# A change to a kernel

A Trainium2 kernel in Tile. Each change is traced through the code before it is run; then its result is given, and at the end why.

## The inputs

From the reference program:

~~~python
D_MODEL = 1024
BATCH = 1
SEQ = 512
DEPTH = 2
CHUNK = 64
EPS = 1e-6
CONV_W = 4
N_BRANCH = 4
BR_WIDTH = D_MODEL // 2
RG_BLOCKS = 8
RG_BLOCK = BR_WIDTH // RG_BLOCKS
RG_C = 8.0
SSD_HEAD_DIM = 64
SSD_HEADS = BR_WIDTH // SSD_HEAD_DIM
SSD_GROUPS = 2
SSD_HPG = SSD_HEADS // SSD_GROUPS
SSD_STATE = 128
SSD_XBC = BR_WIDTH + 2 * SSD_GROUPS * SSD_STATE
ML_HEADS = 4
ML_HEAD_DIM = BR_WIDTH // ML_HEADS
RET_HEADS = 4
RET_QK_DIM = 64
RET_V_DIM = BR_WIDTH // RET_HEADS
ROPE_BASE = 10000.0
IN_WIDTHS = (
    BR_WIDTH, BR_WIDTH,
    SSD_XBC, BR_WIDTH, SSD_HEADS,
    BR_WIDTH, BR_WIDTH, BR_WIDTH, BR_WIDTH, BR_WIDTH,
    ML_HEADS, ML_HEADS,
    RET_HEADS * RET_QK_DIM, RET_HEADS * RET_QK_DIM,
    BR_WIDTH, BR_WIDTH,
    N_BRANCH * D_MODEL,
)
W_IN = sum(IN_WIDTHS)
SPLIT_POINTS = tuple(int(v) for v in np.cumsum(IN_WIDTHS)[:-1])
kernel_name = 'hybrid_rglru_ssd_mlstm_retention_encoder'
_first_inputs = setup_inputs
_narrow_inputs = setup_inputs
~~~

The reference program's inputs, by name, type and shape:

~~~text
x: float32 [1, 512, 1024]
norm_g: float32 [2, 1024]
w_in: float32 [2, 1024, 10768]
a_conv_w: float32 [2, 4, 512]
a_conv_b: float32 [2, 512]
a_gate_a_w: float32 [2, 8, 64, 64]
a_gate_a_b: float32 [2, 512]
a_gate_x_w: float32 [2, 8, 64, 64]
a_gate_x_b: float32 [2, 512]
a_lambda: float32 [2, 512]
b_conv_w: float32 [2, 4, 1024]
b_conv_b: float32 [2, 1024]
b_dt_bias: float32 [2, 8]
b_a_log: float32 [2, 8]
b_d_skip: float32 [2, 8]
b_norm_g: float32 [2, 512]
c_i_bias: float32 [2, 4]
c_f_bias: float32 [2, 4]
c_norm_g: float32 [2, 512]
d_norm_g: float32 [2, 512]
w_branch: float32 [2, 4, 512, 1024]
w_out: float32 [2, 1024, 1024]
final_norm_g: float32 [1024]
~~~

## The kernel

This version passes the check below.

~~~python
import math
from contextlib import ExitStack
import concourse.bass as bass
import concourse.tile as tile
from concourse import mybir
from concourse._compat import with_exitstack
F32 = mybir.dt.float32
F32R = mybir.dt.float32r
AF = mybir.ActivationFunctionType
ALU = mybir.AluOpType
AX = mybir.AxisListType
L = 2
S = 512
D = 1024
P = 128
NT = S // P
W = 512
EPS = 1e-6
KT = D // P
OFF = {}
_o = 0
for _n, _w in (("ax", 512), ("az", 512), ("xbc", 1024), ("bz", 512), ("dt", 8),
               ("cq", 512), ("ck", 512), ("cv", 512), ("co", 512), ("cz", 512),
               ("ci", 4), ("cf", 4), ("dq", 256), ("dk", 256), ("dv", 512),
               ("dz", 512), ("g", 4096)):
    OFF[_n] = _o
    _o += _w
BLOCKS = (
    [("cv", 1)]
    + [("ax", b) for b in range(2)]
    + [("xbc", b) for b in range(4)]
    + [("bz", b) for b in range(2)]
    + [("cq", b) for b in range(2)]
    + [("ck", b) for b in range(2)]
    + [("az", b) for b in range(2)]
)
def plan():
    u = []
    def proj(name, b, w=256):
        for h in range(2):
            u.append(("in", OFF[name] + 256 * b, h))
    def merge(n):
        for b in range(4):
            proj("g", 4 * n + b)
            u.append(("br", n, 256 * b))
    def two(*names):
        for name in names:
            for b in range(2):
                proj(name, b)
    for name, b in BLOCKS:
        proj(name, b)
    merge(0)
    merge(1)
    proj("dq", 0)
    proj("dk", 0)
    two("dv", "co", "cz", "dz")
    merge(2)
    merge(3)
    for b in range(4):
        for h in range(2):
            u.append(("out", 256 * b, h))
    return u
PLAN = plan()
NU = len(PLAN)
WARM = 13
C_ID, C_TRI, C_MID, C_NEG, C_DE, C_CD, C_KD, C_N = (
    0, 128, 256, 384, 512, 516, 518, 522)
D_DM, D_DS, D_COS, D_SIN, D_N = 0, 512, 768, 1024, 1280
(G_NORM, G_ACW, G_ACB, G_ABA, G_ABX, G_LAM, G_BCW, G_BCB, G_BN, G_CN, G_DN, G_N) = (
    0, 8, 24, 28, 32, 36, 40, 72, 80, 84, 88, 92)
@with_exitstack
def body(ctx, tc, x_in, wu, wz, ag, pp, br, fg, cst, cstd, out, xs, rows):
    nc = tc.nc
    mm, V, A, G = nc.tensor.matmul, nc.vector, nc.scalar, nc.gpsimd
    cp = ctx.enter_context(tc.tile_pool(name="cp", bufs=1))
    lp = ctx.enter_context(tc.tile_pool(name="lp", bufs=1))
    wp = ctx.enter_context(tc.tile_pool(name="wp", bufs=1))
    hp = ctx.enter_context(tc.tile_pool(name="hp", bufs=1))
    sp = ctx.enter_context(tc.tile_pool(name="sp", bufs=1))
    pm = ctx.enter_context(tc.tile_pool(name="pm", bufs=4, space=bass.MemoryType.PSUM))
    px = ctx.enter_context(tc.tile_pool(name="px", bufs=8 - 4, space=bass.MemoryType.PSUM))
    NH = 36
    NTR = 10
    NTM = 5
    uid = [0]
    def nm(s):
        uid[0] += 1
        return f"{s}_{uid[0]}"
    def heap(name, shape=(P, 512), dt=F32):
        return hp.tile(list(shape), dt, name=nm(name), tag="h", bufs=NH)
    def tran(name, shape=(P, 512), dt=F32):
        return hp.tile(list(shape), dt, name=nm(name), tag="t", bufs=NTR)
    def tmain(name, shape=(P, 512), dt=F32):
        return hp.tile(list(shape), dt, name=nm(name), tag="tm", bufs=NTM)
    def small(name, shape, bufs=2):
        return sp.tile(list(shape), F32, name=nm(name), tag=name, bufs=bufs)
    def psm(shape=(P, 512)):
        return pm.tile(list(shape), F32, name=nm("pm"), tag="pm")
    def psx(shape=(P, 512)):
        return px.tile(list(shape), F32, name=nm("px"), tag="px")
    def bc(ap, n):
        return ap.unsqueeze(len(ap.shape)).to_broadcast(list(ap.shape) + [n])
    def bc1(ap, n):
        sh = list(ap.shape)
        return ap.unsqueeze(1).to_broadcast([sh[0], n] + sh[1:])
    c = cp.tile([P, C_N], F32, name="cst_sb")
    ident = c[:, C_ID:C_ID + P]
    tri = c[:, C_TRI:C_TRI + P]
    mid = c[:, C_MID:C_MID + P]
    neg = c[:, C_NEG:C_NEG + P]
    prm = [cp.tile([P, G_N], F32, name=f"pp{l}") for l in range(L)]
    brd = [cp.tile([P, 32], F32, name=f"br{l}") for l in range(L)]
    xt = {}
    def load(dst, src):
        tc.keep_in_program_order(nc.sync.dma_start(dst, src))
    def load_x(src, t, h):
        xt[t, h] = heap("x")
        load(xt[t, h], src[t * P:(t + 1) * P, h * 512:(h + 1) * 512])
    ones = cp.tile([P, P], F32, name="ones")
    mhalf = cp.tile([P, 4], F32, name="mhalf")
    phalf = cp.tile([P, 1], F32, name="phalf")
    ptiny = cp.tile([P, 1], F32, name="ptiny")
    pscale = cp.tile([P, 1], F32, name="pscale")
    cd = cp.tile([P, D_N], F32, name="cstd_sb")
    with tc.high_priority():
        load_x(x_in, 0, 0)
        load(ident, cst[:, C_ID:C_ID + P])
        load_x(x_in, 0, 1)
        load(prm[0], pp[0])
        V.memset(ones, 1.0)
        G.memset(mhalf, -0.5)
        warm = psx([P, P])
        for _ in range(WARM):
            mm(warm, ones, ones, start=True, stop=True)
    def late_loads():
        load(brd[0], br[0:1, :].to_broadcast([P, 32]))
        load(c[:, P:], cst[:, P:])
        load(cd, cstd)
        for l in range(1, L):
            load(prm[l], pp[l])
            load(brd[l], br[l:l + 1, :].to_broadcast([P, 32]))
        G.memset(phalf, 0.5)
        G.memset(ptiny, 1e-17)
        G.memset(pscale, 20.0 * math.log(2.0))
    class Stream:
        def __init__(self):
            self.nxt = 0
            self.ready = {}
        def load(self):
            i = self.nxt
            self.nxt += 1
            l, r = divmod(i, NU + 2)
            with tc.high_priority():
                if r < 2:
                    n = 4 * 272
                    src = wz[l, r]
                else:
                    n = 1024
                    src = wu[l * NU + r - 2]
                raw = wp.tile([P, n], F32, name=nm("wr"), tag="wr", bufs=3)
                load(raw, src)
                hi = wp.tile([P, n], F32R, name=nm("wh"), tag="wh", bufs=4)
                lo = wp.tile([P, n], F32R, name=nm("wl"), tag="wl", bufs=4)
                A.copy(hi, raw)
                V.tensor_tensor(lo, raw, hi.bitcast(F32), ALU.subtract)
            self.ready[i] = (hi, lo)
        def get(self, i):
            while self.nxt < min(i + 5, L * (NU + 2)):
                self.load()
            return self.ready.pop(i)
    ws = Stream()
    upos = [0]
    def take(n):
        r = [ws.get(upos[0] + j) for j in range(n)]
        upos[0] += n
        return r
    jobs = []
    credit = [0.0]
    def pump(us):
        credit[0] = min(credit[0] + us, 6.0)
        while jobs and credit[0] > 0:
            try:
                credit[0] -= next(jobs[0][0]) / jobs[0][1]
            except StopIteration:
                jobs.pop(0)
    def drain(job):
        while any(j[0] is job for j in jobs):
            for _ in jobs[0][0]:
                pass
            jobs.pop(0)
    def start(job, rate):
        jobs.append((job, rate))
        return job
    def mm3(ps, lh, ll, rh, rl, first, last):
        mm(ps, lh, rh, start=first, stop=False)
        mm(ps, lh, rl, start=False, stop=False)
        mm(ps, ll, rh, start=False, stop=last)
    def proj_T(acts, consume, nu=2):
        us = take(nu)
        for ct in range(2):
            ps = psm()
            n = 4 * nu
            for j in range(n):
                hi, lo = us[j // 4]
                o = (j % 4) * 256 + ct * P
                mm3(ps, hi[:, o:o + P], lo[:, o:o + P], acts[j][0], acts[j][1],
                    j == 0, j == n - 1)
            consume(ct, ps)
            pump(0.65 * n)
    def proj_N(acts, consume, w=256):
        us = take(2)
        for t in range(NT):
            ps = psm()
            for j in range(8):
                hi, lo = us[j // 4]
                o = (j % 4) * w
                s = slice(t * P, (t + 1) * P)
                mm3(ps[:, :w], acts[j][0][:, s], acts[j][1][:, s],
                    hi[:, o:o + w], lo[:, o:o + w], j == 0, j == 7)
            consume(t, ps)
            pump(2.6)
    def split(hi, lo, src, scale):
        A.activation(hi, src, AF.Copy, scale=scale)
        V.scalar_tensor_tensor(lo, src, scale, hi.bitcast(F32), ALU.mult, ALU.subtract)
    def pair(name):
        return heap(name + "h", dt=F32R), heap(name + "l", dt=F32R)
    def rsqrt(dst, src, mul, n):
        V.tensor_scalar(dst, src, mul, EPS, ALU.mult, ALU.add)
        G.tensor_tensor(dst, dst, mhalf[:, :n], ALU.pow)
    def transpose4(src, w=P):
        ps = psx()
        for j in range(4):
            nc.tensor.transpose(ps[:, j * P:(j + 1) * P], src[:, j * P:(j + 1) * P], ident)
        return ps
    def softplus(dst, v, shape):
        m = small("spm", shape)
        e = small("spe", shape)
        w2 = small("spw", shape)
        V.scalar_tensor_tensor(m, v, -1.0, v, ALU.mult, ALU.max)
        A.activation(e, m, AF.Exp, scale=-1.0)
        V.tensor_scalar(m, e, 2.0, None, ALU.add)
        V.reciprocal(m, m)
        V.tensor_tensor(e, e, m, ALU.mult)
        V.tensor_tensor(w2, e, e, ALU.mult)
        V.tensor_scalar(m, w2, 1.0 / 17, None, ALU.mult)
        for k in (15, 13, 11, 9, 7, 5, 3):
            V.scalar_tensor_tensor(m, m, 1.0 / k, w2, ALU.add, ALU.mult)
        V.scalar_tensor_tensor(m, m, 1.0, e, ALU.add, ALU.mult)
        V.tensor_scalar(e, v, 0.0, None, ALU.max)
        V.scalar_tensor_tensor(dst, m, 2.0, e, ALU.mult, ALU.add)
    def gate2(dst, z):
        A.activation(dst, z, AF.Tanh, scale=0.5)
        V.scalar_tensor_tensor(dst, dst, 1.0, z, ALU.add, ALU.mult)
    ssq = {}
    def square_sum(l, t, col, ap):
        junk = tran("sq")
        A.activation(junk[:, :ap.shape[1]], ap, AF.Square, accum_out=ssq[l][:, t, col:col + 1])
    def partial_sum(l, t):
        v = small("xp", [P, 1], 4)
        V.tensor_reduce(v, ssq[l][:, t, 0:3], AX.X, ALU.add)
        V.tensor_scalar(v, v, 1.0 / D, EPS, ALU.mult, ALU.add)
        return v
    def rstd_of(l, t, part):
        r = small("xr", [P, 1], 4)
        V.tensor_scalar(r, ssq[l][:, t, 3:4], 1.0 / D, part, ALU.mult, ALU.add)
        G.tensor_tensor(r, r, mhalf[:, :1], ALU.pow)
        return r
    def norm_scale(l, t, part):
        r = rstd_of(l, t, part)
        xn = [tmain("xn") for _ in range(2)]
        if l == 0:
            dg = small("dg", [P, P], 2)
            V.tensor_scalar(dg, ident, r, None, ALU.mult)
            return xn, [xt[t, h] for h in range(2)], dg
        for h in range(2):
            V.tensor_scalar(xn[h], xt[t, h], r, None, ALU.mult)
        return xn, xn, None
    def norm_turn(l, t, xs_, hn):
        xn, src, dg = xs_
        for h in range(2):
            ps = psx()
            for j in range(4):
                s = slice(j * P, (j + 1) * P)
                if dg is None:
                    nc.tensor.transpose(ps[:, s], src[h][:, s], ident)
                else:
                    mm(ps[:, s], src[h][:, s], dg, start=True, stop=True)
            o = (slice(None), slice(4 * h, 4 * h + 4), slice(t * P, (t + 1) * P))
            g = prm[l][:, G_NORM + 4 * h:G_NORM + 4 * h + 4]
            V.tensor_tensor(xn[h].rearrange("p (k s) -> p k s", k=4),
                            ps.rearrange("p (k s) -> p k s", k=4), bc(g, P), ALU.mult)
            v = xn[h].rearrange("p (k s) -> p k s", k=4)
            A.copy(hn[0][o], v)
            V.tensor_tensor(hn[1][o], v, hn[0].bitcast(F32)[o], ALU.subtract)
    def new_hn():
        return [hp.tile([P, KT, S], F32R, name=nm("hn"), tag=f"hn{j}", bufs=1) for j in range(2)]
    def load_gates(l):
        r = []
        for j in range(2):
            t = tran("agw")
            nc.scalar.dma_start(t, ag[l, :, 512 * j:512 * j + 512])
            r.append([hp.tile([P, 512], F32R, name=nm("ag"), tag="ag", bufs=4) for _ in range(2)])
            A.copy(r[j][0], t)
            V.tensor_tensor(r[j][1], t, r[j][0].bitcast(F32), ALU.subtract)
        return r
    def conv(ps, p, cw, cb):
        acc = heap("cv")
        A.activation(acc, ps, AF.Identity, scale=p[:, cw + 3:cw + 4], bias=p[:, cb:cb + 1])
        for k in range(1, 4):
            V.scalar_tensor_tensor(acc[:, k:], ps[:, :S - k], p[:, cw + 3 - k:cw + 4 - k],
                                   acc[:, k:], ALU.mult, ALU.add)
        return acc
    def branch_a(l, xcs, agt, ksp, km2):
        p = prm[l]
        rs, es, xs_ = [], [], []
        for ct in range(4):
            xh, xl = tran("xh", dt=F32R), tran("xl", dt=F32R)
            A.copy(xh, xcs[ct])
            V.tensor_tensor(xl, xcs[ct], xh.bitcast(F32), ALU.subtract)
            xs_.append((xh, xl))
            yield 0.6
        for ct in range(4):
            xc = xcs[ct]
            for j, gb in ((1, G_ABX), (0, G_ABA)):
                ps = psx()
                o = slice(ct * P, (ct + 1) * P)
                mm3(ps, agt[j][0][:, o], agt[j][1][:, o], xs_[ct][0], xs_[ct][1], True, True)
                sg = heap("sg") if j == 0 else tran("sg")
                A.activation(sg, ps, AF.Sigmoid, bias=p[:, gb + ct:gb + ct + 1])
                if j == 1:
                    V.tensor_tensor(xc, xc, sg, ALU.mult)
                else:
                    rs.append(sg)
            yield 1.0
        for ct in range(4):
            e = heap("eA")
            A.activation(e, rs[ct], AF.Exp, scale=km2[:, ct:ct + 1])
            A.activation(rs[ct], rs[ct], AF.Tanh, scale=ksp[:, ct:ct + 1])
            A.activation(e, e, AF.Identity, scale=0.5, bias=phalf)
            es.append(e)
            yield 1.0
        qs = [heap("qA") for _ in range(4)]
        with tc.high_priority():
            for ct in range(4):
                A.activation(qs[ct], rs[ct], AF.Ln, scale=2.0 ** 40, bias=ptiny)
        yield 1.0
        for ct in range(4):
            A.activation(qs[ct], qs[ct], AF.Exp, scale=-0.5, bias=pscale)
        yield 1.0
        for ct in range(4):
            xc, t, q, e = xcs[ct], rs[ct], qs[ct], es[ct]
            d, s = tran("dA"), tran("sA")
            V.tensor_tensor(s, t, q, ALU.mult)
            V.scalar_tensor_tensor(d, t, 1.0, e, ALU.add, ALU.mult)
            V.scalar_tensor_tensor(e, d, 2.0, e, ALU.subtract, ALU.mult)
            A.activation(d, s, AF.Square)
            yield 1.2
            V.tensor_tensor(xc, xc, e, ALU.mult)
            V.tensor_tensor(d, t, d, ALU.subtract)
            V.tensor_tensor(d, d, q, ALU.mult)
            V.scalar_tensor_tensor(t, t, 1.0, e, ALU.subtract, ALU.mult)
            V.scalar_tensor_tensor(s, d, 0.5, s, ALU.mult, ALU.add)
            yield 1.2
            V.scalar_tensor_tensor(s, s, -2.0, xc, ALU.mult, ALU.mult)
            V.tensor_tensor_scan(xc, t, s, 0.0, ALU.mult, ALU.add)
            yield 1.2
    def layer(l, hn):
        p, b = prm[l], brd[l]
        sm = lp.tile([P, NT, 16], F32, name=nm("sm"), tag="sm", bufs=1)
        v1 = []
        for t in range(NT):
            v1.append(heap("v1", [P, 4, 129]))
            tc.keep_in_program_order(G.memset(v1[t][:, :, 128:129], 1.0))
        def use_v(blk):
            def f(t, ps):
                if blk == 0:
                    V.tensor_tensor(sm[:, t, :], ps[:, 256:272], b[:, 0:16], ALU.add)
                A.copy(v1[t][:, 2 * blk:2 * blk + 2, 0:128],
                       ps[:, 0:256].rearrange("p (h d) -> p h d", d=P))
            return f
        proj_N(hn, use_v(0), 272)
        proj_N(hn, use_v(1))
        agt = load_gates(l)
        half = lp.tile([P, 52], F32, name=nm("half"), tag="half", bufs=1)
        V.tensor_scalar(half[:, 0:40], p[:, G_BCW:G_BCW + 40], 0.5, None, ALU.mult)
        V.tensor_scalar(half[:, 40:44], p[:, G_BN:G_BN + 4], 0.5, None, ALU.mult)
        V.tensor_scalar(half[:, 44:48], p[:, G_CN:G_CN + 4], 0.25, None, ALU.mult)
        V.tensor_scalar(half[:, 48:52], p[:, G_DN:G_DN + 4], 0.5, None, ALU.mult)
        ksp = lp.tile([P, 4], F32, name=nm("ksp"), tag="ksp", bufs=1)
        nl = small("nl", [P, 4])
        V.tensor_scalar(nl, p[:, G_LAM:G_LAM + 4], -1.0, None, ALU.mult)
        softplus(ksp, nl, [P, 4])
        km2 = lp.tile([P, 4], F32, name=nm("km2"), tag="km2", bufs=1)
        V.tensor_scalar(km2, ksp, -8.0, None, ALU.mult)
        V.tensor_scalar(ksp, ksp, 4.0, None, ALU.mult)
        na = lp.tile([P, 8], F32, name=nm("na"), tag="na", bufs=1)
        A.activation(na, b[:, 16:24], AF.Exp)
        a = lp.tile([P, NT, 12], F32, name=nm("a"), tag="a", bufs=1)
        dt_ = lp.tile([P, NT, 12], F32, name=nm("dt"), tag="dt", bufs=1)
        V.tensor_scalar(sm[:, :, 8:12], sm[:, :, 8:12], -1.0, None, ALU.mult)
        softplus(dt_, sm[:, :, 0:12], [P, NT, 12])
        V.scalar_tensor_tensor(a[:, :, 0:8], dt_[:, :, 0:8], -1.0, bc1(na, NT), ALU.mult, ALU.mult)
        V.tensor_scalar(a[:, :, 8:12], dt_[:, :, 8:12], -1.0, None, ALU.mult)
        ps = psx([P, 3, NT, 12])
        mm(ps[:, 0], tri, a, start=True, stop=True)
        mm(ps[:, 1], ones, a, start=True, stop=True)
        mm(ps[:, 2], mid, a, start=True, stop=True)
        ea = lp.tile([P, 2, NT, 8], F32, name=nm("ea"), tag="ea", bufs=1)
        A.activation(ea, ps[:, 0:2, :, 0:8], AF.Exp)
        fcs = lp.tile([P, 2, NT, 4], F32, name=nm("fcs"), tag="fcs", bufs=1)
        V.tensor_copy(fcs, ps[:, 0:2, :, 8:12])
        am = lp.tile([P, NT, 12], F32, name=nm("am"), tag="am", bufs=1)
        V.tensor_copy(am[:, :, 0:8], ps[:, 2, :, 0:8])
        V.tensor_tensor(am[:, :, 8:12], sm[:, :, 12:16], ps[:, 2, :, 8:12], ALU.subtract)
        psf, psi = psx([4, 512]), psx([4, 512])
        for t in range(NT):
            s = slice(t * P, (t + 1) * P)
            nc.tensor.transpose(psf[:, s], a[:, t, 8:12], ident)
            nc.tensor.transpose(psi[:, s], sm[:, t, 12:16], ident)
        fT = tran("fT", [4, 512])
        A.copy(fT, psf)
        mT = heap("mT", [4, 512])
        V.tensor_tensor_scan(mT, fT, psi, 0.0, ALU.add, ALU.max)
        psB, psC = psx([8, 512]), psx([4, 512])
        for t in range(NT):
            s = slice(t * P, (t + 1) * P)
            mm(psB[:, s], a[:, t, 0:8], mid, start=True, stop=True)
            mm(psC[:, s], a[:, t, 8:12], mid, start=True, stop=True)
        rB, rC = tran("rB", [8, 512]), tran("rC", [4, 512])
        A.copy(rB, psB)
        nc.sync.dma_start(rows[l, 0:8], rB)
        V.tensor_tensor(rC, psC, mT, ALU.subtract)
        nc.sync.dma_start(rows[l, 8:12], rC)
        mk = small("mk", [4, NT, 4])
        mTv = mT.rearrange("h (t s) -> h t s", s=P)
        V.tensor_tensor(mk, mTv[:, :, P - 1:P].to_broadcast([4, NT, 4]),
                        bc1(c[0:4, C_KD:C_KD + 4], NT), ALU.mult)
        ps = psx([P, 2, NT, 4])
        mm(ps[:, 0], ones[0:4, :], mk, start=True, stop=True)
        for t in range(NT):
            nc.tensor.transpose(ps[:, 1, t, :], mT[:, t * P:(t + 1) * P], ident[0:4, 0:4])
        mend = small("mend", [P, NT + 1, 4])
        V.memset(mend[:, 0, :], 0.0)
        V.tensor_copy(mend[:, 1:, :], ps[:, 0])
        mtok = small("mtok", [P, NT, 4])
        V.tensor_copy(mtok, ps[:, 1])
        em = lp.tile([P, NT, 4], F32, name=nm("em"), tag="em", bufs=1)
        A.activation(em, mtok, AF.Exp, scale=-1.0)
        V.tensor_tensor(fcs[:, 0], fcs[:, 0], mend[:, 0:NT, :], ALU.add)
        V.tensor_tensor(fcs[:, 0], fcs[:, 0], mtok, ALU.subtract)
        V.tensor_tensor(fcs[:, 1], fcs[:, 1], mend[:, 0:NT, :], ALU.add)
        V.tensor_tensor(fcs[:, 1], fcs[:, 1], mend[:, 1:, :], ALU.subtract)
        V.tensor_scalar(fcs, fcs, 0.0, None, ALU.min)
        A.activation(fcs, fcs, AF.Exp)
        xcs = [None] * 4
        for blk in range(2):
            def use_ax(ct, ps, blk=blk):
                k = 2 * blk + ct
                xcs[k] = conv(ps, p, G_ACW + 4 * k, G_ACB + k)
            proj_T(hn, use_ax)
        jA = start(branch_a(l, xcs, agt, ksp, km2), 0.3)
        hA = xcs
        xbc = [None] * 8
        for blk in range(4):
            def use_xbc(ct, ps, blk=blk):
                k = 2 * blk + ct
                acc = conv(ps, half, 4 * k, 32 + k)
                t = tmain("th")
                A.activation(t, acc, AF.Tanh)
                V.scalar_tensor_tensor(acc, t, 1.0, acc, ALU.add, ALU.mult)
                xbc[k] = acc
            proj_T(hn, use_xbc)
        def finish(y, t, yT, gcol):
            ps = transpose4(y)
            s = slice(t * P, (t + 1) * P)
            for j in range(4):
                A.activation(yT[j][:, s], ps[:, j * P:(j + 1) * P], AF.Copy,
                             scale=half[:, gcol + j:gcol + j + 1])
        zB = [heap("zB") for _ in range(NT)]
        for blk in range(2):
            def use_bz(t, ps, blk=blk):
                gate2(zB[t][:, 256 * blk:256 * blk + 256], ps[:, 0:256])
            proj_N(hn, use_bz)
        yB = [None] * 4
        jB = start(branch_b(l, b, xbc, zB, am, dt_, ea, yB, finish), 1.1)
        qT, kT = [None] * 4, [None] * 4
        for blk in range(2):
            def use_q(ct, ps, blk=blk):
                k = 2 * blk + ct
                qT[k] = heap("qT")
                A.copy(qT[k], ps)
            proj_T(hn, use_q)
        for blk in range(2):
            def use_k(ct, ps, blk=blk):
                k = 2 * blk + ct
                kT[k] = heap("kT")
                A.activation(kT[k], ps, AF.Copy, scale=float(P) ** -0.5)
            proj_T(hn, use_k)
        drain(jA)
        yA = [None] * 4
        for blk in range(2):
            def use_az(ct, ps, blk=blk):
                k = 2 * blk + ct
                z = heap("yA")
                gate2(z, ps)
                V.scalar_tensor_tensor(z, z, 0.5, hA[k], ALU.mult, ALU.mult)
                yA[k] = z
            proj_T(hn, use_az)
        md = [None] * KT
        mp = [None] * KT
        def merge(n, y):
            yT = []
            for k in range(4):
                h, q = pair("y")
                A.copy(h, y[k])
                V.tensor_tensor(q, y[k], h.bitcast(F32), ALU.subtract)
                yT.append((h, q))
            for blk in range(4):
                th = [None, None]
                def use_g(ct, ps):
                    th[ct] = tmain("tg")
                    A.activation(th[ct], ps, AF.Tanh, scale=0.5)
                def use_up(ct, ps, blk=blk):
                    k = 2 * blk + ct
                    if n == 0:
                        md[k] = heap("md")
                        V.scalar_tensor_tensor(md[k], th[ct], 1.0, ps, ALU.add, ALU.mult)
                        return
                    V.scalar_tensor_tensor(th[ct], th[ct], 1.0, ps, ALU.add, ALU.mult)
                    V.tensor_tensor(md[k], md[k], th[ct], ALU.add)
                    if n == 3:
                        mp[k] = pair("mp")
                        A.activation(mp[k][0], md[k], AF.Copy, scale=0.5)
                        V.scalar_tensor_tensor(mp[k][1], md[k], 0.5, mp[k][0].bitcast(F32),
                                               ALU.mult, ALU.subtract)
                proj_T(hn, use_g)
                proj_T(yT, use_up, 1)
        merge(0, yA)
        drain(jB)
        hC = []
        jC = start(branch_c(l, qT, kT, v1, am, fcs, em, hC), 0.4)
        merge(1, yB)
        qk = [[None] * NT for _ in range(2)]
        for j in range(2):
            cos = cd[:, D_COS + 128 * j:D_COS + 128 * j + 128].rearrange("p (t i) -> p t i", t=NT)
            sin = cd[:, D_SIN + 128 * j:D_SIN + 128 * j + 128].rearrange("p (t i) -> p t i", t=NT)
            def use_qk(t, ps, j=j, cos=cos, sin=sin):
                r = heap("qk", [P, 4, 2, 32])
                v = ps[:, 0:256].rearrange("p (h i) -> p h i", i=32)
                u = tmain("rope", [P, 2, 4, 2, 32])
                V.tensor_tensor(u[:, 0].rearrange("p h e i -> p (h e) i"), v, bc1(cos[:, t, :], 8), ALU.mult)
                V.tensor_tensor(u[:, 1].rearrange("p h e i -> p (h e) i"), v, bc1(sin[:, t, :], 8), ALU.mult)
                V.tensor_tensor(r[:, :, 0, :], u[:, 0, :, 0, :], u[:, 1, :, 1, :], ALU.subtract)
                V.tensor_tensor(r[:, :, 1, :], u[:, 1, :, 0, :], u[:, 0, :, 1, :], ALU.add)
                qk[j][t] = r
            proj_N(hn, use_qk)
        vD = [heap("vD") for _ in range(NT)]
        for blk in range(2):
            def use_vd(t, ps, blk=blk):
                A.copy(vD[t][:, 256 * blk:256 * blk + 256], ps[:, 0:256])
            proj_N(hn, use_vd)
        drain(jC)
        yDr = []
        jD = start(branch_d(qk, vD, yDr), 0.35)
        tC = [heap("tC") for _ in range(NT)]
        for blk in range(2):
            def use_o(t, ps, blk=blk):
                o = slice(256 * blk, 256 * blk + 256)
                A.activation(tC[t][:, o], ps[:, 0:256], AF.Tanh, scale=0.5)
                V.scalar_tensor_tensor(hC[t][:, o], tC[t][:, o], 1.0, hC[t][:, o], ALU.add, ALU.mult)
            proj_N(hn, use_o)
        for blk in range(2):
            def use_cz(t, ps, blk=blk):
                gate2(tC[t][:, 256 * blk:256 * blk + 256], ps[:, 0:256])
            proj_N(hn, use_cz)
        def finish_cd(y, z, yT, mul, gcol):
            for j in range(4):
                yT[j] = heap("yC")
            for t in range(NT):
                head_norm(y[t], z[t], mul)
                yield 1.2
                finish(y[t], t, yT, gcol)
                yield 1.2
        drain(jD)
        yC = [None] * 4
        jF = start(finish_cd(hC, tC, yC, 0.25 / P, 44), 1.0)
        tD = [heap("tD") for _ in range(NT)]
        for blk in range(2):
            def use_dz(t, ps, blk=blk):
                gate2(tD[t][:, 256 * blk:256 * blk + 256], ps[:, 0:256])
            proj_N(hn, use_dz)
        drain(jF)
        yD = [None] * 4
        jG = start(finish_cd(yDr, tD, yD, 1.0 / P, 48), 0.5)
        merge(2, yC)
        drain(jG)
        merge(3, yD)
        src = x_in if l == 0 else xs
        for t in range(NT):
            for h in range(2):
                load_x(src, t, h)
        return mp
    def head_norm(y, z, mul):
        sq = tran("sq")
        A.activation(sq, y, AF.Square)
        ss = small("hs", [P, 4])
        V.tensor_reduce(ss, sq.rearrange("p (h d) -> p h d", d=P), AX.X, ALU.add)
        r = small("hr", [P, 4])
        rsqrt(r, ss, mul, 4)
        y3 = y.rearrange("p (h d) -> p h d", d=P)
        V.tensor_tensor(y3, y3, bc(r, P), ALU.mult)
        V.tensor_tensor(y, y, z, ALU.mult)
    def spread(l, h):
        r = tran("row", [P, NT, P])
        nc.sync.dma_start(r.rearrange("p t l -> p (t l)"), rows[l, h:h + 1, :].to_broadcast([P, 512]))
        return r
    def branch_b(l, b, xbc, zB, am, dt_, ea, yB, finish):
        BT, CT = xbc[4:6], xbc[6:8]
        xd, xdt, Bt = [], [], []
        for t in range(NT):
            s = slice(t * P, (t + 1) * P)
            ps = psx()
            for j in range(4):
                nc.tensor.transpose(ps[:, j * P:(j + 1) * P], xbc[j][:, s], ident)
            v = ps.rearrange("p (h d) -> p h d", d=64)
            xdt.append(heap("xdt"))
            V.tensor_tensor(xdt[t].rearrange("p (h d) -> p h d", d=64), v, bc(dt_[:, t, 0:8], 64), ALU.mult)
            xd.append(heap("xd"))
            V.tensor_tensor(xd[t].rearrange("p (h d) -> p h d", d=64), v, bc(b[:, 24:32], 64), ALU.mult)
            yield 1.3
        for q in range(2):
            ps = psx()
            for j in range(4):
                t, g = 2 * q + j // 2, j % 2
                nc.tensor.transpose(ps[:, j * P:(j + 1) * P], BT[g][:, t * P:(t + 1) * P], ident)
            Bt.append(heap("Bt"))
            A.copy(Bt[q], ps)
        for g in range(2):
            ps = psx()
            for t in range(NT):
                s = slice(t * P, (t + 1) * P)
                mm(ps[:, s], BT[g][:, s], CT[g][:, s], start=True, stop=True)
            cbm = tran("cbm", [P, NT, P])
            V.tensor_tensor(cbm, ps.rearrange("p (t l) -> p t l", l=P), bc1(tri, NT), ALU.mult)
            M = []
            dend = small("dend", [P, NT, 4])
            row = spread(l, 4 * g)
            for e in range(4):
                h = 4 * g + e
                E = heap("E", [P, NT, P])
                for t in range(NT):
                    V.tensor_scalar(E[:, t], row[:, t], am[:, t, h:h + 1], 0.0, ALU.subtract, ALU.min)
                if e < 3:
                    row = spread(l, h + 1)
                A.activation(E, E, AF.Exp)
                V.tensor_copy(dend[:, :, e], E[:, :, P - 1])
                V.tensor_tensor(E, E, cbm, ALU.mult)
                M.append(E)
                yield 1.4
            st = None
            for t in range(NT):
                s = slice(t * P, (t + 1) * P)
                cs = slice(256 * g, 256 * g + 256)
                ps = psx([P, 2, 256])
                for e in range(4):
                    o = 256 * g + 64 * e
                    mm(ps[:, 0, 64 * e:64 * e + 64], M[e][:, t, :], xdt[t][:, o:o + 64], start=True, stop=True)
                if t > 0:
                    mm(ps[:, 1], CT[g][:, s], st, start=True, stop=True)
                if t < NT - 1:
                    xe = tran("xe", [P, 4, 64])
                    V.tensor_tensor(xe, xdt[t][:, cs].rearrange("p (h d) -> p h d", d=64),
                                    bc(dend[:, t, :], 64), ALU.mult)
                    pst = psx([P, 256])
                    mm(pst, Bt[t // 2][:, (t % 2) * 256 + g * P:(t % 2) * 256 + g * P + P],
                       xe.rearrange("p h d -> p (h d)"), start=True, stop=True)
                    new = tran("stB", [P, 256])
                    if t == 0:
                        V.tensor_copy(new, pst)
                    else:
                        V.tensor_tensor(new.rearrange("p (h d) -> p h d", d=64),
                                        st.rearrange("p (h d) -> p h d", d=64),
                                        bc(ea[:, 1, t, 4 * g:4 * g + 4], 64), ALU.mult)
                        V.tensor_tensor(new, new, pst, ALU.add)
                if t > 0:
                    yo = tran("yo", [P, 4, 64])
                    V.tensor_tensor(yo, ps[:, 1].rearrange("p (h d) -> p h d", d=64),
                                    bc(ea[:, 0, t, 4 * g:4 * g + 4], 64), ALU.mult)
                    V.tensor_tensor(xd[t][:, cs], xd[t][:, cs], yo.rearrange("p h d -> p (h d)"), ALU.add)
                V.tensor_tensor(xd[t][:, cs], xd[t][:, cs], ps[:, 0], ALU.add)
                if t < NT - 1:
                    st = new
                yield 1.5
        for j in range(4):
            yB[j] = heap("yB")
        for t in range(NT):
            V.tensor_tensor(xd[t], xd[t], zB[t], ALU.mult)
            sq = tran("sq")
            ss = small("bs", [P, 1])
            A.activation(sq, xd[t], AF.Square, accum_out=ss)
            r = small("brr", [P, 1])
            rsqrt(r, ss, 0.25 / W, 1)
            V.tensor_scalar(xd[t], xd[t], r, None, ALU.mult)
            yield 0.5
            finish(xd[t], t, yB, 40)
            yield 1.2
    def branch_c(l, qT, kT, v1, am, fcs, em, hC):
        Ps, Ks = [], []
        row = spread(l, 8)
        for h in range(4):
            E = tran("EC", [P, NT, P])
            for t in range(NT):
                V.scalar_tensor_tensor(E[:, t], row[:, t], am[:, t, 8 + h:9 + h], neg, ALU.add, ALU.add)
            if h < 3:
                row = spread(l, 9 + h)
            A.activation(E, E, AF.Exp)
            ps = psx([P, NT, P])
            for t in range(NT):
                s = slice(t * P, (t + 1) * P)
                mm(ps[:, t], kT[h][:, s], qT[h][:, s], start=True, stop=True)
            Pm = heap("PC", [P, NT, P])
            V.tensor_tensor(Pm, ps, E, ALU.mult)
            Ps.append(Pm)
            ps = psx([P, NT, P])
            for t in range(NT - 1):
                nc.tensor.transpose(ps[:, t], kT[h][:, t * P:(t + 1) * P], ident)
            ke = heap("ke", [P, NT - 1, P])
            V.tensor_tensor(ke, ps[:, 0:NT - 1], E[:, 0:NT - 1, P - 1:P].to_broadcast([P, NT - 1, P]), ALU.mult)
            Ks.append(ke)
            yield 2.8
        st = None
        for t in range(NT):
            s = slice(t * P, (t + 1) * P)
            num = tran("num", [P, 4, 129])
            for j in range(2):
                hs = slice(2 * j, 2 * j + 2)
                pi = psx([P, 2, 129])
                for i in range(2):
                    h = 2 * j + i
                    mm(pi[:, i], Ps[h][:, t], v1[t][:, h], start=True, stop=True)
                if t == 0:
                    A.copy(num[:, hs], pi)
                    continue
                pq = psx([P, 2, 129])
                for i in range(2):
                    h = 2 * j + i
                    mm(pq[:, i], qT[h][:, s], st[:, h], start=True, stop=True)
                V.tensor_tensor(num[:, hs], pq, bc(fcs[:, 0, t, hs], 129), ALU.mult)
                V.tensor_tensor(num[:, hs], num[:, hs], pi, ALU.add)
            if t < NT - 1:
                new = tran("stC", [P, 4, 129])
                for j in range(2):
                    pc = psx([P, 2, 129])
                    for i in range(2):
                        h = 2 * j + i
                        mm(pc[:, i], Ks[h][:, t], v1[t][:, h], start=True, stop=True)
                    if t == 0:
                        V.tensor_copy(new[:, 2 * j:2 * j + 2], pc)
                    else:
                        for i in range(2):
                            h = 2 * j + i
                            V.scalar_tensor_tensor(new[:, h], st[:, h], fcs[:, 1, t, h:h + 1], pc[:, i],
                                                   ALU.mult, ALU.add)
                st = new
            yield 2.2
            dn = small("dn", [P, 4])
            den = num[:, :, 128]
            V.scalar_tensor_tensor(dn, den, -1.0, den, ALU.mult, ALU.max)
            V.tensor_tensor(dn, dn, em[:, t], ALU.max)
            V.reciprocal(dn, dn)
            h_ = heap("hC")
            V.tensor_tensor(h_.rearrange("p (h d) -> p h d", d=P), num[:, :, 0:128], bc(dn, P), ALU.mult)
            hC.append(h_)
            yield 1.0
    def branch_d(qk, vD, ys):
        qT = [heap("dqT") for _ in range(2)]
        kT = [heap("dkT") for _ in range(2)]
        kd = []
        for t in range(NT):
            s = slice(t * P, (t + 1) * P)
            ps = psx()
            for j in range(4):
                src = qk[j // 2][t].rearrange("p h e i -> p (h e i)")
                o = (j % 2) * P
                nc.tensor.transpose(ps[:, j * P:(j + 1) * P], src[:, o:o + P], ident)
            for j in range(2):
                A.copy(qT[j][:, s], ps[:, j * P:(j + 1) * P])
                A.copy(kT[j][:, s], ps[:, (2 + j) * P:(3 + j) * P])
            if t < NT - 1:
                kv = qk[1][t].rearrange("p h e i -> p h (e i)")
                V.tensor_tensor(kv, kv, bc(c[:, C_DE:C_DE + 4], 64), ALU.mult)
            kd.append(qk[1][t])
            yield 1.0
        qs = []
        for j in range(2):
            q = heap("dqs")
            V.tensor_tensor(q.rearrange("p (t l) -> p t l", l=P), qT[j].rearrange("p (t l) -> p t l", l=P),
                            bc1(cd[:, D_DS + j * P:D_DS + (j + 1) * P], NT), ALU.mult)
            qs.append(q)
        In = []
        for h in range(4):
            r = slice(64 * (h % 2), 64 * (h % 2) + 64)
            ps = psx([P, NT, P])
            for t in range(NT):
                s = slice(t * P, (t + 1) * P)
                mm(ps[:, t], kT[h // 2][r, s], qT[h // 2][r, s], start=True, stop=True)
            i_ = heap("In", [P, NT, P])
            V.tensor_tensor(i_, ps, bc1(cd[:, D_DM + h * P:D_DM + (h + 1) * P], NT), ALU.mult)
            In.append(i_)
            yield 0.7
        st = None
        for t in range(NT):
            s = slice(t * P, (t + 1) * P)
            y = heap("yD")
            yv = y.rearrange("p (i j d) -> p i j d", i=2, j=2)
            for j in range(2):
                ps = psx([P, 2, P])
                r = slice(64 * j, 64 * j + 64)
                for i in range(2):
                    h = 2 * i + j
                    mm(ps[:, i], In[h][:, t], vD[t][:, h * P:(h + 1) * P], start=True, stop=t == 0)
                    if t > 0:
                        mm(ps[:, i], qs[i][r, s], st[r, i], start=False, stop=True)
                A.copy(yv[:, :, j], ps)
            ys.append(y)
            if t < NT - 1:
                pst = psx([P, 2, P])
                kv = kd[t].rearrange("p h e i -> p h (e i)")
                for h in range(4):
                    r = slice(64 * (h % 2), 64 * (h % 2) + 64)
                    mm(pst[r, h // 2], kv[:, h], vD[t][:, h * P:(h + 1) * P], start=True, stop=True)
                new = tran("stD", [P, 2, P])
                for j in range(2):
                    if t == 0:
                        V.tensor_copy(new[:, j], pst[:, j])
                    else:
                        V.scalar_tensor_tensor(new[:, j], st[:, j], c[:, C_CD + j:C_CD + j + 1], pst[:, j],
                                               ALU.mult, ALU.add)
                st = new
            yield 1.2
    ssq[0] = cp.tile([P, NT, 4], F32, name="ssq0")
    hn2 = new_hn()
    hn = [(hn2[0][:, k], hn2[1][:, k]) for k in range(KT)]
    with tc.high_priority():
        V.memset(ssq[0], 0.0)
        load_x(x_in, 1, 0)
        load_x(x_in, 1, 1)
        turn = []
        for t in range(NT):
            for h in range(2):
                square_sum(0, t, 2 * h + 1, xt[t, h])
            ws.load()
            if t < 2:
                for h in range(2):
                    load_x(x_in, t + 2, h)
            turn.append((0, t, norm_scale(0, t, partial_sum(0, t)), hn2))
        for args in turn:
            norm_turn(*args)
        late_loads()
    for l in range(L):
        mp = layer(l, hn)
        ssq[l + 1] = cp.tile([P, NT, 4], F32, name=f"ssq{l + 1}")
        if l + 1 < L:
            hn2 = new_hn()
            hn = [(hn2[0][:, k], hn2[1][:, k]) for k in range(KT)]
        else:
            fgt = []
            for h in range(2):
                fgt.append(hp.tile([P, 512], F32, name=nm("fgt"), tag="ag", bufs=4))
                nc.scalar.dma_start(fgt[h], fg[:, h * 512:(h + 1) * 512].to_broadcast([P, 512]))
        xo, parts, turn = {}, {}, []
        for blk in range(4):
            def use_out(t, ps, blk=blk):
                if turn:
                    norm_turn(*turn.pop())
                x_ = xt[t, blk // 2][:, 256 * (blk % 2):256 * (blk % 2) + 256]
                V.tensor_tensor(x_, x_, ps[:, 0:256], ALU.add)
                square_sum(l + 1, t, blk, x_)
                if blk == 1 and l + 1 == L:
                    xo[t] = heap("xo")
                    V.tensor_tensor(xo[t], xt[t, 0], fgt[0], ALU.mult)
                if blk == 2:
                    parts[t] = partial_sum(l + 1, t)
                if blk < 3:
                    return
                if l + 1 < L:
                    for h in range(2):
                        nc.scalar.dma_start(xs[t * P:(t + 1) * P, h * 512:(h + 1) * 512], xt[t, h])
                    turn.append((l + 1, t, norm_scale(l + 1, t, parts[t]), hn2))
                else:
                    r = rstd_of(l + 1, t, parts[t])
                    for h in range(2):
                        o = xo[t] if h == 0 else tmain("o")
                        if h == 0:
                            A.activation(o, o, AF.Copy, scale=r)
                        else:
                            V.scalar_tensor_tensor(o, xt[t, h], r, fgt[h], ALU.mult, ALU.mult)
                        (nc.scalar if h == 0 else nc.sync).dma_start(
                            out[t * P:(t + 1) * P, h * 512:(h + 1) * 512], o)
            proj_N(mp, use_out)
        if turn:
            norm_turn(*turn.pop())
def _constants(np):
    i = np.arange(P, dtype=np.float64)
    s, t = i[:, None], i[None, :]
    c = np.zeros((P, C_N))
    d = np.zeros((P, D_N))
    c[:, C_ID:C_ID + P] = np.eye(P)
    c[:, C_TRI:C_TRI + P] = s <= t
    c[:, C_MID:C_MID + P] = np.where(s < P // 2, -1.0 * (s > t), s <= t)
    c[:, C_NEG:C_NEG + P] = np.where(s <= t, 0.0, -1e30)
    lg = np.log1p(-np.exp2(-5.0 - np.arange(4)))
    for h in range(4):
        d[:, D_DM + h * P:D_DM + (h + 1) * P] = np.where(t >= s, np.exp(lg[h] * np.maximum(t - s, 0)), 0.0)
        c[:, C_DE + h] = np.exp(lg[h] * (P - 1 - i))
        r = slice(64 * (h % 2), 64 * (h % 2) + 64)
        o = D_DS + (h // 2) * P
        d[r, o:o + P] = np.exp(lg[h] * (t + 1))
        c[r, C_CD + h // 2] = np.exp(lg[h] * P)
        c[h, C_KD + h] = 1.0
    f4 = np.float32
    inv = f4(10000.0) ** (-np.arange(32, dtype=f4) / f4(32))
    ang = (np.arange(S, dtype=f4)[:, None] * inv.astype(f4)).astype(np.float64)
    for j, m in ((0, 1.0), (1, 0.125)):
        for o, f in ((D_COS, np.cos), (D_SIN, np.sin)):
            d[:, o + 128 * j:o + 128 * j + 128] = (m * f(ang)).reshape(NT, P, 32).transpose(1, 0, 2).reshape(P, 128)
    return c.astype(np.float32), d.astype(np.float32)
def kernel(**inputs):
    import numpy as np
    import concourse.bacc as bacc
    from concourse.bass_utils import run_bass_kernel_spmd
    I = {k: np.asarray(v) for k, v in inputs.items()}
    w_in, w_br, w_out = I["w_in"], I["w_branch"], I["w_out"]
    def tile_k(m):
        return m.reshape(4, P, -1).transpose(1, 0, 2).reshape(P, -1)
    wu = np.empty((L * NU, P, 1024), np.float32)
    wz = np.empty((L, 2, P, 4 * 272), np.float32)
    for l in range(L):
        for i, u in enumerate(PLAN):
            if u[0] == "in":
                m = w_in[l, 512 * u[2]:512 * u[2] + 512, u[1]:u[1] + 256]
            elif u[0] == "br":
                m = w_br[l, u[1], :, u[2]:u[2] + 256]
            else:
                m = w_out[l, 512 * u[2]:512 * u[2] + 512, u[1]:u[1] + 256]
            wu[l * NU + i] = tile_k(m)
        for h in range(2):
            rows = w_in[l, 512 * h:512 * h + 512]
            m = np.concatenate([rows[:, OFF["cv"]:OFF["cv"] + 256], rows[:, OFF["dt"]:OFF["dt"] + 8],
                                rows[:, OFF["cf"]:OFF["cf"] + 4], rows[:, OFF["ci"]:OFF["ci"] + 4]], axis=1)
            wz[l, h] = tile_k(m)
    ag = np.zeros((L, P, 2, 4, P), np.float32)
    for j, name in enumerate(("a_gate_a_w", "a_gate_x_w")):
        for ct in range(4):
            for q in range(2):
                r = slice(64 * q, 64 * q + 64)
                ag[:, r, j, ct, r] = I[name][:, 2 * ct + q]
    ag = ag.reshape(L, P, 1024)
    def cols(v):
        return v.reshape(L, -1, P).transpose(0, 2, 1)
    def taps(v):
        return v.reshape(L, 4, -1, P).transpose(0, 3, 2, 1).reshape(L, P, -1)
    pp = np.concatenate([cols(I["norm_g"]), taps(I["a_conv_w"]), cols(I["a_conv_b"]), cols(I["a_gate_a_b"]),
                         cols(I["a_gate_x_b"]), cols(I["a_lambda"]), taps(I["b_conv_w"]), cols(I["b_conv_b"]),
                         cols(I["b_norm_g"]), cols(I["c_norm_g"]), cols(I["d_norm_g"])], axis=2)
    br = np.concatenate([I["b_dt_bias"], I["c_f_bias"], I["c_i_bias"], I["b_a_log"], I["b_d_skip"]], axis=1)
    arrays = {
        "x": I["x"].reshape(S, D), "wu": wu, "wz": wz, "ag": ag, "pp": pp, "br": br,
        "fg": I["final_norm_g"].reshape(1, D),
    }
    arrays["cst"], arrays["cstd"] = _constants(np)
    arrays = {k: np.ascontiguousarray(v) for k, v in arrays.items()}
    nc = bacc.Bacc("TRN2", target_bir_lowering=False, num_devices=1)
    args = [nc.dram_tensor(f"in_{k}_dram", v.shape, mybir.dt.from_np(v.dtype), kind="ExternalInput").ap()
            for k, v in arrays.items()]
    o = nc.dram_tensor("out_0_dram", (S, D), F32, kind="ExternalOutput").ap()
    with tile.TileContext(nc) as tc:
        with tc.tile_pool(name="dram", bufs=1, space=bass.MemoryType.DRAM) as dp:
            xs = dp.tile([S, D], F32, name="xs")
            rows = dp.tile([L, 12, S], F32, name="rows")
            body(tc, *args, o, xs, rows)
    r = run_bass_kernel_spmd(nc, [{f"in_{k}_dram": v for k, v in arrays.items()}], core_ids=[0])
    return r.results[0]["out_0_dram"].reshape(1, S, D)
~~~

## The check

Each version is built for the chip and then run in the instruction-level simulator with its race detector on. The run must end, and the outputs must be finite and agree with the reference within bounds. A version can fail by a data race, a semaphore race, a deadlock, NaN or inf, wrong values, a read of memory that it has not written, or a refusal by the build. The simulator fills memory that was never written with NaN and refuses most reads of bytes that still belong to an earlier tile. Tile gives a tile its slot at its first write; tiles of one tag take their slots in the order in which the code first writes them, while other ready work may be reordered; a deadlock over slots is found when the kernel is built.

## Change 1, to the kernel above

~~~diff
--- before.py
+++ after.py
@@ -79,7 +79,7 @@
     sp = ctx.enter_context(tc.tile_pool(name="sp", bufs=1))
     pm = ctx.enter_context(tc.tile_pool(name="pm", bufs=4, space=bass.MemoryType.PSUM))
     px = ctx.enter_context(tc.tile_pool(name="px", bufs=8 - 4, space=bass.MemoryType.PSUM))
-    NH = 36
+    NH = 34
     NTR = 10
     NTM = 5
     uid = [0]
@@ -157,15 +157,14 @@
                 else:
                     n = 1024
                     src = wu[l * NU + r - 2]
-                raw = wp.tile([P, n], F32, name=nm("wr"), tag="wr", bufs=3)
-                load(raw, src)
-                hi = wp.tile([P, n], F32R, name=nm("wh"), tag="wh", bufs=4)
-                lo = wp.tile([P, n], F32R, name=nm("wl"), tag="wl", bufs=4)
-                A.copy(hi, raw)
-                V.tensor_tensor(lo, raw, hi.bitcast(F32), ALU.subtract)
+                hi = wp.tile([P, n], F32R, name=nm("wh"), tag="wh", bufs=6)
+                lo = wp.tile([P, n], F32R, name=nm("wl"), tag="wl", bufs=6)
+                tc.keep_in_program_order(G.dma_start(hi, src))
+                A.activation(lo, hi.bitcast(F32), AF.Copy, scale=-1.0)
+                G.dma_start(lo, src, accum_op=ALU.add)
             self.ready[i] = (hi, lo)
         def get(self, i):
-            while self.nxt < min(i + 5, L * (NU + 2)):
+            while self.nxt < min(i + 6, L * (NU + 2)):
                 self.load()
             return self.ready.pop(i)
     ws = Stream()
~~~

### Trace

1. The hunks in order:
 - `NH = 36` becomes `34`: tag "h" of `hp` loses two slots of 2064 bytes (the `[P, 4, 129]` tiles).
 - Tag "wr" (3 slots) goes; "wh" and "wl" go from 4 to 6 slots each, 4352 bytes a slot.
 - `load(raw, src)` on the sync queue becomes `G.dma_start(hi, src)`; the ScalarE copy and the VectorE subtract become `A.activation(lo, ..., scale=-1.0)` and `G.dma_start(lo, src, accum_op=ALU.add)`.
 - Prefetch `i + 5` becomes `i + 6`.

2. Are the new operands legal? The source is F32 and the destination F32R. The Trainium skill's DMA page says that a float32r destination always casts, and that cast and accumulate belong to the GpSimd queue. Both transfers are issued from `G`. ScalarE reads `hi` and writes `lo` in SBUF. Whether one transfer may both cast and accumulate the skill does not say; nothing printed refuses it.

3. Are the values right? `hi` is the rounded weight, `lo` becomes `-hi`, then `src - hi`. That equals the old subtraction, up to rounding.

4. Is the accumulate ordered? It reads and writes `lo` after the activation wrote it, a tracked dependency with a completion semaphore. No other DMA touches those bytes meanwhile. The matmuls read `lo` after the second DMA. Closed by the tile dependencies.

5. Do the weight slots deadlock? `take(2)` calls `get(0)`, which loads 0 to 5, and `get(1)`, which loads 6. Unit 6 needs the slot of unit 0, whose matmuls need only units 0 and 1, already loaded. A middle `take(2)` at i wants i+6 and waits for unit i. At the end `min(..., L * (NU + 2))` stops it. This closes.

6. Space: weights 11 × 4352 = 47872 become 12 × 4352 = 52224, +4352. Heap slots padded to 2080: −4160. Net +192. Total after: `cp` 9088, `lp` 1600, `wp` 52224, heap 34 × 2080 = 70720, "t" 20800, "tm" 10240, "ag" 8192, `hn` 32768, `sp` 3392, together 209024. The limit is about 208 KiB. It fits.

7. Do 34 heap slots hold the live tiles? `pump` decides the interleaving. With no jobs the credit is 6 when `jA` starts at rate 0.3. Its yields sum to 2.4 + 4 + 4 + 2 + 14.4 = 26.8, costing 89.33. Budget after the pumps: xbc, 6 + 7 × 5.2 = 42.4; bz, + 8 × 2.6 = 63.2; q, + 4 × 5.2 = 84.0; then 89.2 after `kT[0]` and 94.4 after `kT[1]`.

8. First trips: after xbc, `v1` 4, `xcs` 4, `rs` 4, `es` 4, `qs` 4, `xbc` 8 give 28. The four `zB` tiles come while the tail of `jA` releases `qs[0]`, `es[0]` and `rs[0]`; the peak is 30. By 63.2 the count is 26. The q blocks peak at 28. All are below 34.

9. Middle trip: at 94.4 `jA` has ended and `jB` runs with 5.07 credit at rate 1.1. Live: `v1` 4, `xcs` 4 (kept as `hA` for `use_az`), `xbc` 8, `zB` 4, `qT` 4, `kT` 2, together 26. Four steps cost 4 × 1.182 = 4.73, so a fifth starts. The `xdt` and `xd` pairs bring 32 after t = 2. The last transposes release `xbc[0:4]`, and the t = 3 pair brings 30. The two `Bt` tiles make 32, `BT[0]` is released after the g = 0 `cbm` product (31), and the first `E` makes 32.

10. Next `kT[2]` is written: 33. Credit is −0.93 + 5.2 = 4.27, so three more `E` tiles are written in this pump: 34, 35, 36. The sum confirms it: `v1` 4, `xcs` 4, `BT[1]` 1, `CT` 2, `zB` 4, `qT` 4, `kT` 3, `xdt` 4, `xd` 4, `Bt` 2, `E` 4 = 36. The old constant is exactly this number.

11. Does `kT[3]` as a 37th tile contradict the passing code? Its write may wait while the independent g = 0 state steps run; those first-write no heap tile, and after t = 3 they release four `E` tiles and `CT[0]`. With 36 slots this closes.

12. With 34 slots, the third `E` (e = 2) is the 35th. Can anything be released without it?
 - `M` tiles are last read by `mm(ps[:, 0, ...], M[e][:, t, :], ...)` for t = 3, behind state steps that need `dend` from all four `E` tiles. The same holds for `xdt`, `Bt` and `CT[0]`.
 - `BT[1]` and `CT[1]` are read for g = 1, whose `ps` is a "px" tile placed after the `pst` tiles of g = 0, which need `xe` and so `dend`.
 - `xcs` waits for `use_az`, which writes new heap tiles `yA` later in the tag order.
 - `v1`, `qT` and `kT` wait for `branch_c`, whose "px" tiles, `PC` and `ke` come later in the order of their tags.
 - `zB` and `xd` wait for the tail of `branch_b`, after the `yB` tiles.
 Every release lies behind the write that wants the slot. Reordering other ready work cannot help, since heap first writes keep code order.

13. Does the `G` ordering matter as well? The in-order `G` instructions include the `v1` memsets; those need only earlier releases. No further cycle appears there.

14. Weighing: the less certain point is the cast-and-accumulate DMA, which no printed rule refuses. The heap cycle follows from fixed pump arithmetic in layer 0 and holds on every schedule. The forecast is a deadlock over the "h" slots, found when the kernel is built.

Verdict before the run: it deadlocks (chance of passing: 8 in 100).

### Result

The version deadlocked.

~~~text
DeadlockException: Deadlock detected!
Tile half_969_6475 (needed by I-6476, InstTensorScalarPtr from kernel.py::384) is waiting for a slot of tag 'half' of pool 'lp' (bufs=1); all of that tag's slots are held by half_85_535.
Tile E_285_1796 (needed by I-1797, InstTensorScalarPtr from kernel.py::651) is waiting for a slot of tag 'h' of pool 'hp' (bufs=34); all of that tag's slots are held by Bt_268_1720, Bt_270_1727, E_275_1739, E_283_1786, cv_120_690, cv_122_720, cv_128_760, cv_130_790, cv_185_1091, cv_194_1142, cv_201_1183, kT_252_1648, kT_254_1677, kT_282_1784, qT_232_1496, qT_236_1529, qT_242_1573, qT_246_1606, v1_57_278, v1_58_280, v1_59_282, v1_60_284, xd_257_1686, xd_260_1695, xd_263_1704, xd_266_1713, xdt_256_1684, xdt_259_1693, xdt_262_1702, xdt_265_1711, zB_205_1201, zB_206_1202, zB_207_1203, zB_208_1204.
Tile pm_367_2180 (needed by I-2181, InstMatmult from kernel.py::194) is waiting for a slot of tag 'pm' of pool 'pm' (bufs=4); all of that tag's slots are held by pm_292_1826, pm_316_1927, pm_327_1996, pm_352_2091.
If the tiles on a line above must be live at the same time, raise bufs= for their tag or give some of them another tag.
  line 976, in kernel: with tile.TileContext(nc) as tc:
~~~

## Trying a fix

Step 12 found this fault. The message's `E_285_1796` is its third `E`, the 35th tile of tag `h`; the 34 holders contain `E_275_1739` and `E_283_1786`. The set-off line is `NH = 34`. This repair takes 36 slots, and 192 bytes under the 212992 limit, taken here from one `wl` slot.

~~~diff
--- before.py
+++ after.py
@@ -80,5 +80,5 @@
     pm = ctx.enter_context(tc.tile_pool(name="pm", bufs=4, space=bass.MemoryType.PSUM))
     px = ctx.enter_context(tc.tile_pool(name="px", bufs=8 - 4, space=bass.MemoryType.PSUM))
-    NH = 34
+    NH = 36
     NTR = 10
     NTM = 5
@@ -159,5 +159,5 @@
                     src = wu[l * NU + r - 2]
                 hi = wp.tile([P, n], F32R, name=nm("wh"), tag="wh", bufs=6)
-                lo = wp.tile([P, n], F32R, name=nm("wl"), tag="wl", bufs=6)
+                lo = wp.tile([P, n], F32R, name=nm("wl"), tag="wl", bufs=5)
                 tc.keep_in_program_order(G.dma_start(hi, src))
                 A.activation(lo, hi.bitcast(F32), AF.Copy, scale=-1.0)
~~~

Tag `h` again holds the 36 tiles live in layer 0. Space is 209024 + 4160 − 4352 = 208832, which fits. With five `wl` slots, unit i+5 waits for the matmuls of unit i, whose operands come earlier; the passing code had four slots and a comparable prefetch. The remaining risk is numerical: if the accumulating DMA rounds the source to F32R before its add, `lo` becomes nearly zero. That path has not yet been run. Chance of passing: 62 in 100.

The patched version passed the check.

The pass confirms that 36 slots of `h` end the deadlock and that the cast-and-accumulate path meets the bounds; neither hunk was tested alone, and the patched version was not run on a chip. The patch cures the fault and gives up one `wl` slot of the change. The cause's "192 bytes under the 212992 limit" is loose: 36 slots with six `wl` slots come to 213184, over the limit of about 208 KiB; the patched total is 208832.

## Why change 1 failed

Tile gives a tile its slot at its first write, and the first writes of one tag keep code order. A write that finds no free slot waits for a holder's last use; when each holder's last use lies behind that write, reordering other work cannot help. The 36 slots of the old `NH`, exactly the peak of step 10, protected these lines before the change.

On a chip. The build stops while the instructions are being ordered, so no program exists and nothing reaches a chip.

The trace in hindsight. Steps 9, 10 and 12 decided it, and their counts hold, as do the pump arithmetic (89.33, 94.4, 5.07, 4.27) and the space total of 209024. At least two details are false, and neither of these changes the verdict. In step 5 `get(0)` loads only units 4 and 5, because the four `ws.load()` calls before `layer` have already loaded 0 to 3. In step 12 the last reads of `zB[0]` and `xd[0]` come before the first write of the `yB` tiles, which is in `finish`; what holds the `zB` and `xd` tiles back is the sums into `xd`, which need the matmuls over all the `E` tiles.

The open doubt of steps 2 and 14, the cast-and-accumulate DMA, is settled for this check only: the patched version keeps `G.dma_start(lo, src, accum_op=ALU.add)`. It was a doubt, not a second fault.

To carry over. When a change lowers the `bufs` of a tag shared by interleaved jobs, run the `pump` credit by hand and count the live tiles at the peak, here the four `E` tiles plus `kT[2]`, then check whether any holder's last read can come before the waiting first write.
